# A change to a kernel

A Trainium2 kernel in Tile. Each change is traced through the code before it is run; then its result is given, and at the end why.

## The inputs

From the reference program:

~~~python
D_MODEL = 1024
BATCH = 1
SEQ = 128
DEPTH = 2
DEC_BATCH = 1
DEC_SEQ = 1024
PAST_LEN = 128
GRID_W = 64
N_HEADS = 8
N_KV_HEADS = 2
HEAD_DIM = 64
ATTN_WIDTH = N_HEADS * HEAD_DIM
KV_WIDTH = N_KV_HEADS * HEAD_DIM
CONV_WIDTH = D_MODEL // 4
CONV_GROUPS = 4
CONV_KSIZE = 31
HYENA_WIDTH = D_MODEL // 4
HYENA_ORDER = 2
HYENA_SHORT = 3
HYENA_POS_BANDS = 16
HYENA_POS_DIM = 1 + 2 * HYENA_POS_BANDS
HYENA_FILTER_HIDDEN = 64
HYENA_MIN_DECAY = math.log(1e-2) / 1.5
HYENA_MAX_DECAY = math.log(1e-2) / 0.3
MIX_WIDTH = ATTN_WIDTH + CONV_WIDTH + HYENA_WIDTH
IN_WIDTH = ATTN_WIDTH + 2 * KV_WIDTH + 2 * CONV_WIDTH + (HYENA_ORDER + 1) * HYENA_WIDTH
IN_SPLITS = (ATTN_WIDTH, ATTN_WIDTH + KV_WIDTH, ATTN_WIDTH + 2 * KV_WIDTH,
             ATTN_WIDTH + 2 * KV_WIDTH + 2 * CONV_WIDTH)
FFN_DIM = 2816
FFN_KSIZE = 3
ROPE_BASE = 10000.0
NORM_EPS = 1e-6
Q_BLOCK = 128
kernel_name = "hybrid_conv_gqa_hyena_prefix_dit_step"
~~~

The reference program's inputs, by name, type and shape:

~~~text
x_prompt: float32 [1, 128, 1024]
x_sample: float32 [1, 1024, 1024]
cache_k: float32 [1, 2, 128, 2, 64]
cache_v: float32 [1, 2, 128, 2, 64]
c: float32 [1, 1024]
c_ctx: float32 [1024]
norm1: float32 [2, 1024]
norm2: float32 [2, 1024]
w_mod: float32 [2, 1024, 6144]
b_mod: float32 [2, 6144]
w_in: float32 [2, 1024, 2048]
q_norm: float32 [2, 64]
k_norm: float32 [2, 64]
conv_dw_w: float32 [2, 31, 256]
conv_dw_b: float32 [2, 256]
conv_gn_w: float32 [2, 256]
conv_gn_b: float32 [2, 256]
conv_pw_w: float32 [2, 256, 256]
conv_pw_b: float32 [2, 256]
hy_short_w: float32 [2, 3, 768]
hy_short_b: float32 [2, 768]
hy_f_w1: float32 [2, 33, 64]
hy_f_b1: float32 [2, 64]
hy_f_w2: float32 [2, 64, 64]
hy_f_b2: float32 [2, 64]
hy_f_w3: float32 [2, 64, 1024]
hy_f_b3: float32 [2, 1024]
hy_freq: float32 [2, 64]
hy_bias: float32 [2, 2, 256]
w_o: float32 [2, 1024, 1024]
ffn_w_up: float32 [2, 1024, 5632]
ffn_dw_w: float32 [2, 3, 5632]
ffn_dw_b: float32 [2, 5632]
ffn_w_down: float32 [2, 2816, 1024]
final_norm: float32 [1024]
~~~

## The kernel

This version passes the check below. Parts that the changes do not touch are left out, as marked.

~~~python
import math
from contextlib import ExitStack
import numpy as np
import concourse.bass as bass
import concourse.tile as tile
from concourse import mybir
F32 = mybir.dt.float32
F32R = mybir.dt.float32r
AF = mybir.ActivationFunctionType
ALU = mybir.AluOpType
AX = mybir.AxisListType
DM = 1024
NP = 128
L = 1024
NT = NP + L
DEPTH = 2
EPS = 1e-6
SQH = math.sqrt(0.5)
SEG = [(0, 384), (384, 768), (768, 1152)]
PARTS = {0: [(0, 0, 128), (1, 128, 384)], 1: [(1, 384, 768)], 2: [(1, 768, 1152)]}
V_N1, V_N2, V_BMOD, V_QN, V_KN, V_CW, V_CB, V_GW, V_GB, V_PB = 0, 8, 16, 64, 65, 66, 128, 130, 132, 134
V_SW, V_SB, V_FW, V_FB, V_FN, NV = 136, 154, 160, 292, 336, 344
RESIDUES = [0, 4, 2, 6, 1, 5, 3, 7]
PAIRS = [(0, 4), (2, 6), (1, 3), (5, 7)]
MIX = [6, 7, 4, 5, 0, 1, 2, 3]
def _split(a):
    a = np.asarray(a, np.float64)
    m, e = np.frexp(a)
    hi = np.ldexp(np.round(m * 4096.0) / 4096.0, e)
    lo = a - hi
    m, e = np.frexp(lo)
    lo = np.ldexp(np.round(m * 4096.0) / 4096.0, e)
    return hi.astype(np.float32), lo.astype(np.float32)
def _constants():
# ... lines 35 to 43 left out
    def pack(mats, pairs):
        out = []
        for pr in pairs:
            h = [_split(m) for r in pr for m in mats[r]]
            out.append(np.concatenate([x[0] for x in h] + [x[1] for x in h], axis=1))
        return np.stack(out)
    c["dftf"] = pack(fwd, [(q, q + 4) for q in range(4)])
    c["dfti"] = pack(inv, PAIRS)
    o = []
    for r in range(8):
        h = [_split(m) for m in flt[r]]
        o.append(np.concatenate([x[0] for x in h] + [x[1] for x in h], axis=1))
    c["dfte"] = np.stack(o)
    th = math.pi * ((2 * k + 1) * p % 512) / 256.0
    h = [_split(m) for m in (np.cos(th), -np.sin(th))]
    hi_ = [_split(m) for m in (np.cos(th).T / NP, -np.sin(th).T / NP)]
    c["dftp"] = np.stack([np.concatenate([x[0] for x in y] + [x[1] for x in y], axis=1) for y in (h, hi_)])
    z, win = [], []
    delta = np.abs(np.linspace(math.log(1e-2) / 1.5, math.log(1e-2) / 0.3, 256, dtype=np.float32))
    for n in (NP, L):
        t = np.linspace(0.0, 1.0, n, dtype=np.float32)[:, None]
        w = np.float32(2.0 * math.pi) * np.arange(n, dtype=np.float32)[:, None] / np.float32(n)
        b = np.linspace(1e-4, 15, 16, dtype=np.float32)[None, :]
        z.append(np.concatenate([t, np.cos(b * w), np.sin(-b * w)], axis=-1).T)
        win.append(np.exp(-t * delta[None, :]))
    c["ztab"] = np.concatenate(z, axis=1).astype(np.float32)
    ws = win[1].reshape(128, 8, 256)
    c["win"] = np.concatenate([ws, win[0][:, None, :]], axis=1).astype(np.float32).reshape(128, 9 * 256)
    inv_f = np.float32(10000.0) ** (-np.arange(0, 32, 2, dtype=np.float32) / np.float32(32))
    t = np.arange(L)
# ... lines 74 to 93 left out
SEGF = [(0, 386, 0, 386), (386, 770, 386, 770), (770, 1154, 770, 1152)]
P2_TAPS, TAPS_PRIO = 6, 300
SIDE_TAPS = 10
OUT_PRIO = 100
ORDER = [([10, 11, 12, 13, 14, 15, 0, 4, 5, 1, 8, 6, 9, 7, 2, 3], 9), ([10, 11, 12, 13, 14, 15, 0, 4, 5, 1, 8, 6, 9, 7, 2, 3], 9)]
MX_LAG = 1
def MX_NOW(j, half):
    return j == 0 and half == 0
class Kern:
    def __init__(self, ctx, tc, ins, outs, dbg=None):
        self.tc, self.nc, self.i, self.o = tc, tc.nc, ins, outs
        self.dbg = dbg or {}
        self.one = ctx.enter_context(tc.tile_pool(name="one", bufs=1))
        self.wp = ctx.enter_context(tc.tile_pool(name="wp", bufs=2))
        self.sm = ctx.enter_context(tc.tile_pool(name="sm", bufs=2))
        self.dp = ctx.enter_context(tc.tile_pool(name="dp", bufs=1, space=bass.MemoryType.DRAM))
        self.pa = ctx.enter_context(tc.tile_pool(name="pa", bufs=1, space=bass.MemoryType.PSUM))
        self.n = 0
        self.kept = {}
        self.wl_eng = tc.nc.gpsimd
        self.norm_pool = (2, 5)
    def uid(self):
        self.n += 1
        return self.n
    def ring(self, ctx, name, m, t, side=None):
        r = {}
        if m:
            r["m"] = self.pool(ctx, name + "m", m, side)
        r["t"] = self.psum(ctx, name + "t", t, side)
        return r
    def psum(self, ctx, name, bufs, side=None):
        return ctx.enter_context(self.tc.tile_pool(name=name, bufs=bufs, space=bass.MemoryType.PSUM, side=side, reuse_waits="tile"))
    def use(self, r):
        self.r = r
    def stream(self, gen, r):
        while True:
            old, self.r = self.r, r
            try:
                x = next(gen, Kern)
            finally:
                self.r = old
            if x is Kern:
                return
            yield x
    def pool(self, ctx, name, bufs, side=None):
        return ctx.enter_context(self.tc.tile_pool(name=name, bufs=bufs, side=side, reuse_waits="tile"))
    def M(self, name, dt=F32):
        return self.r["m"].tile([128, 512], dt, tag="m", name=name)
    def T(self, name):
        return self.r["t"].tile([128, 512], F32, tag="t", name=name)
    def N(self, name, tag, bufs, dt=F32):
        return (self.rp if tag == "rp" else self.np).tile([128, 384], dt, tag=tag, name=name, bufs=bufs)
    def A(self, name):
        return self.pa.tile([128, 512], F32, tag="t", name=name)
    def small(self, shape, name, dt=F32, bufs=2):
        return self.sm.tile(shape, dt, tag=name, name=name, bufs=bufs)
    def dram(self, shape, name):
        return self.dp.tile(shape, F32, name=name, tag=name)
    def dump(self, name, ap, off=None):
        if name in self.dbg:
            d = self.dbg[name]
            self.nc.sync.dma_start(d if off is None else off(d), ap)
    def act(self, out, in_, f=AF.Identity, **k):
        return self.nc.scalar.activation(out, in_, f, **k)
    def tt(self, out, a, b, op, eng=None):
        return (eng or self.nc.vector).tensor_tensor(out, a, b, op=op)
    def add(self, out, a, b, eng=None):
        return self.tt(out, a, b, ALU.add, eng)
    def sub(self, out, a, b, eng=None):
        return self.tt(out, a, b, ALU.subtract, eng)
    def mul(self, out, a, b, eng=None):
        return self.tt(out, a, b, ALU.mult, eng)
    def stt(self, out, a, s, b, op0, op1, eng=None):
        return (eng or self.nc.vector).scalar_tensor_tensor(out, a, s, b, op0=op0, op1=op1)
    def soon(self):
        return self.tc.high_priority(offset=OUT_PRIO)
    def hilo(self, hi, lo, src, hi_eng="act", lo_eng=None):
        if hi_eng == "act":
            self.nc.scalar.copy(hi, src)
        else:
            hi_eng.tensor_copy(hi, src)
        self.tt(lo, src, hi.bitcast(F32), ALU.subtract, lo_eng)
    def mm(self, out, l, r, start, stop):
        self.nc.tensor.matmul(out, l, r, start=start, stop=stop)
    def mm3(self, out, lh, ll, rh, rl, start, stop):
        self.mm(out, lh, rh, start, False)
        self.mm(out, lh, rl, False, False)
        self.mm(out, ll, rh, False, stop)
    def tr(self, out, in_):
        n = in_.shape[0]
        self.nc.tensor.transpose(out, in_, self.ident[:n, :n])
    def const(self, out, name, k):
        if (name, k) in self.kept:
            self.nc.sync.dma_start(out.bitcast(F32), self.kept[name, k][:])
        else:
            self.nc.gpsimd.dma_start(out, self.i[name][k])
            d = self.kept[name, k] = self.dram(list(out.shape), f"{name}{k}r")
            self.nc.sync.dma_start(d[:], out.bitcast(F32))
    def wload(self, src):
        nc = self.nc
        raw = self.wp.tile([128, 512], F32, tag="wr", name="wraw", bufs=2)
        wh = self.wp.tile([128, 512], F32R, tag="wh", name="whi", bufs=4)
        wl = self.wp.tile([128, 512], F32R, tag="wl", name="wlo", bufs=4)
        nc.sync.dma_start(raw[:], src)
        self.hilo(wh[:], wl[:], raw[:], lo_eng=self.wl_eng)
        return wh, wl
    def wqueue(self, srcs, ahead=2, prio=0):
        q, got, pos = list(srcs), [], [0]
        def get(more=ahead):
            k = pos[0]
            pos[0] += 1
            while len(got) < min(len(q), k + 1 + more):
                with self.tc.high_priority(offset=prio):
                    got.append(self.wload(q[len(got)]))
            w, got[k] = got[k], None
            return w
        return get
    def dense(self, w, xh, xl, name, by_seg=False, order=range(8), segs=SEG, tick=None):
        ts = [self.T(name) for _ in segs]
        def part(h, wh, wl, t, a, b):
            for k in range(4):
                n = 4 * h + k
                c = order[n]
                self.mm3(t[:, : b - a], wh[:, 128 * k : 128 * k + 128], wl[:, 128 * k : 128 * k + 128],
                         xh[c][:, a:b], xl[c][:, a:b], n == 0, n == 7)
# ... lines 219 to 231 left out
    def setup(self):
        nc, i = self.nc, self.i
        cst = self.one.tile([128, 262], F32, name="cst")
# ... lines 235 to 237 left out
        self.eps = self.one.tile([128, 3], F32, name="eps")
        nc.vector.memset(self.eps[:, 0:1], EPS)
        nc.vector.memset(self.eps[:, 1:2], 64 * EPS)
        nc.vector.memset(self.eps[:, 2:3], 1.0)
        self.ones = self.eps[:, 2:3].to_broadcast([128, 64])
        cd = self.one.tile([128, 16], F32, name="cd")
        nc.sync.dma_start(cd[:], i["cond"])
        self.vec = []
        for l in range(DEPTH):
            v = self.one.tile([128, NV], F32, name=f"vec{l}")
            nc.sync.dma_start(v[:], i["vec"][l])
            self.vec.append(v)
        self.modT = [self.one.tile([128, 2, 48], F32, name=f"mod{l}") for l in range(DEPTH)]
        self.aff = [self.one.tile([128, 2, 2, 8], F32, name=f"aff{l}") for l in range(DEPTH)]
        self.cwh = [self.one.tile([128, 62], F32, name=f"cwh{l}") for l in range(DEPTH)]
        self.cws = [self.one.tile([128, 30], F32, name=f"cws{l}") for l in range(DEPTH)]
        self.gnh = [self.one.tile([128, 4], F32, name=f"gnh{l}") for l in range(DEPTH)]
        for l in range(DEPTH):
            nc.vector.tensor_scalar(self.cwh[l][:], self.vec[l][:, V_CW : V_CW + 62], 0.5, None, op0=ALU.mult)
            h = self.cwh[l][:].rearrange("p (c k) -> p c k", c=2)
            self.add(self.cws[l][:].rearrange("p (c k) -> p c k", c=2), h[:, :, 0:30:2], h[:, :, 1:31:2])
            nc.vector.tensor_scalar(self.gnh[l][:], self.vec[l][:, V_GW : V_GW + 4], 0.5, None, op0=ALU.mult)
        self.cpad = self.one.tile([128, 8, 32], F32, name="cpad")
        nc.gpsimd.memset(self.cpad[:], 0.0)
        self.act(self.cpad[:, :, 0:2], cd[:].rearrange("p (a b) -> p a b", a=8), AF.Silu)
        self.hidD = self.dram([128, NT], "hidD")
        self.khD = [self.dram([2, 4, 128, 1024], f"khD{l}") for l in range(DEPTH)]
# ... lines 265 to 273 left out
        self.kpD = self.dram([128, 128], "kpD")
# ... lines 275 to 277 left out
    def mod(self, l, b, wm, n):
        nc, m = self.nc, None
        for k0 in range(0, 8, n):
            ws = []
            for k in range(k0, k0 + n):
                w = wm.tile([128, 2048], F32, tag="wm", name="wmod")
# ... lines 284 to 290 left out
            if m is None:
                m = wm.tile([128, 512], F32, tag="modm", name="modm", bufs=1)
# ... lines 293 to 304 left out
        for which, bank, off, nv in ((0, 0, 8, V_N1), (1, 2, 32, V_N2)):
# ... lines 306 to 310 left out
    def rms_acc(self, acc, c, x, seg, eng=None):
        a, b = seg
        self.rms_add(acc[:, a:b], x[:, a:b], c == 0, eng)
    def rms_add(self, acc, x, first, eng):
        if first:
            self.act(acc, x, AF.Square)
        else:
            m = self.M("sq")[:, : x.shape[-1]]
            self.act(m, x, AF.Square)
            self.add(acc, acc, m, eng)
    def rms_of(self, acc, seg):
        nc = self.nc
        a, b = seg
        t = self.A("rms")
        for j in range(3):
            self.mm(t[:, 2 * j : 2 * j + 2], acc[:, a + 128 * j : a + 128 * j + 128], self.inv1k, True, True)
        sd = self.small([128, 3], "sd")
        self.act(sd[:], t[:, 0:6].rearrange("p (a b) -> p a b", b=2)[:, :, 0], AF.Sqrt, bias=self.eps[:, 0:1])
        rr = self.small([128, 3], "rr")
        nc.vector.reciprocal(rr[:], sd[:])
        return rr
    def rms_rows(self, rr):
        R = self.A("rmsb")
        for j in range(3):
            self.mm(R[:, 128 * j : 128 * j + 128], rr[:, j : j + 1].to_broadcast([128, 128]), self.ident, True, True)
        m = self.N("rms", "nsq", 3)
        self.nc.scalar.copy(m[:], R[:, :384])
        return m
    def norm_seg(self, l, which, x, rr, hh, hl, s):
        nc, sh, g = self.nc, 0 if which == 0 else 24, self.nc.gpsimd
        a, b = SEG[s]
        R = self.rms_rows(rr)
        for c in range(8):
            y, xc = self.N("nt", "nw", 4), x(c, a, b)
            hi, lo = hh[c][:, a:b], hl[c][:, a:b]
            AB = [(u - a, v - a, self.aff[l][:, which, cond, c : c + 1], self.modT[l][:, cond, sh + c : sh + c + 1]) for cond, u, v in PARTS[s]]
# ... lines 347 to 358 left out
        def part(h, n, t, s):
            a, b = SEG[s]
            for k in range(4):
                for n_, t_ in zip(n, t):
                    wh, wl = ws[n_][h]
                    self.mm3(t_[:, : b - a], wh[:, 128 * k : 128 * k + 128], wl[:, 128 * k : 128 * k + 128],
                             hh[4 * h + k][:, a:b], hl[4 * h + k][:, a:b], h + k == 0, h == 1 and k == 3)
        def norm(s, rr):
            self.norm_seg(l, which, x, rr, hh, hl, s)
# ... lines 368 to 391 left out
    def sums64(self, xs, t=None, n0=0):
        t = self.A("s64") if t is None else t
        n = n0
        for x in xs:
            for j in range(0, x.shape[-1], 128):
                self.mm(t[:, 2 * n : 2 * n + 2], x[:, j : j + 128], self.sel, True, True)
                n += 1
        return t[:, : 2 * n].rearrange("p (n e) -> p n e", e=2)
    def bcast64(self, r, n0, n1, name):
        R = self.A(name)
        for j in range(n0, n1):
            for u in range(2):
                self.mm(R[64 * u : 64 * u + 64, 128 * (j - n0) : 128 * (j - n0) + 128],
                        r[:, j, u : u + 1].to_broadcast([128, 64]), self.ident, True, True)
        return R
    def sin(self, y, n):
        nc = self.nc
        MAG = 12582912.0
# ... lines 410 to 419 left out
    def filter_mlp(self, fp):
        nc, i = self.nc, self.i
        z, n = fp.tile([128, NT], F32, tag="z", name="z"), fp.tile([128, 384], F32, tag="sn", name="sn")
        y = [fp.tile([128, NT], F32, tag="y0", name="y0"), z]
        hw = fp.tile([128, 259], F32, tag="hw", name="hw")
# ... lines 425 to 438 left out
    def filt_taps(self, l, o, r):
# ... lines 440 to 442 left out
        else:
            w = f.p.tile([128, 256], F32, tag="win", name="win", bufs=2)[:]
# ... lines 445 to 456 left out
        x = f.p.tile([128, 1024], F32R, tag="fe", name="eos", bufs=2)
        self.hilo(x[:, 0:512], x[:, 512:1024], eo[:])
        return x
    def filt_mat(self, p, r, bufs, keep=True):
        t = p.tile([128, 768], F32R, tag="fm", name="fmt", bufs=bufs)
        if keep:
            self.const(t[:], "dfte", r)
        else:
            self.nc.gpsimd.dma_start(t[:], self.i["dfte"][r])
        return t
    def filt(self, l, fp, eng=None, mats=None):
        nc = self.nc
        class f:
            p = fp
            hid = fp.tile([65, NT], F32, tag="fhid", name="fhid", bufs=1)
# ... lines 472 to 479 left out
        for o in range(2):
            f.w3[o] = fp.tile([65, 512], F32, tag="fw3", name="fw3", bufs=1)
# ... lines 482 to 485 left out
            f.hb[o] = fp.tile([1, 256], F32, tag="fhb", name="fhb", bufs=1)
# ... lines 487 to 490 left out
    def filt_one(self, l, o, eng):
        nc, f = self.nc, self.f
        xs = {}
        def two(name):
            t = f.p.tile([128, 1024], F32, tag="fb", name=name, bufs=7)
            return t[:, 0:512], t[:, 512:1024]
        def comp(r, c):
            x, mt = xs[r]
            t = self.T("fc")
            for half in range(2):
                m = c + half
                self.mm3(t[:, 256 * half : 256 * half + 256], mt[:, 128 * m : 128 * m + 128], mt[:, 384 + 128 * m : 512 + 128 * m],
                         x[:, 256 * half : 256 * half + 256], x[:, 512 + 256 * half : 768 + 256 * half], True, True)
            return t
        def load(r):
            xs[r] = (self.filt_taps(l, o, r), f.mats[r] if o == 0 and f.mats else self.filt_mat(f.p, r, 3 - l))
        def ahead(r):
            n = RESIDUES.index(r) + 1
            if n < 8:
                load(RESIDUES[n])
# ... lines 511 to 548 left out
        A, B = self.M("fA")[:], self.M("fB")[:]
        C, D = d1i, d3r
# ... lines 551 to 557 left out
        def v(x):
            return x.rearrange("p (c x) -> p c x", c=2)
        for n, (E, X, sc) in enumerate(((E0, O0, 1.0), (E2, O2, 1.0))):
            t = f.p.tile([128, 1024], F32, tag="fb", name="fK", bufs=7)
# ... lines 562 to 566 left out
        for n, sc in ((2, SQH), (3, -SQH)):
            t = f.p.tile([128, 1024], F32, tag="fb", name="fK", bufs=7)
# ... lines 569 to 574 left out
    def filt_prompt(self, l, o, eng=None):
        nc, f = self.nc, self.f
        x = self.filt_taps(l, o, 8)
        F = f.p.tile([128, 768], F32R, tag="fm", name="fmt", bufs=3 - l)
# ... lines 579 to 588 left out
    def H(self, name, dt=F32):
        return self.hy.tile([128, 1024], dt, tag="h", name=name)
    def short(self, l, m, ts):
        nc, v = self.nc, self.vec[l]
        raw = self.hs.tile([128, 1156], F32, tag="raw", name="raw", bufs=1)
# ... lines 594 to 601 left out
        z = self.hs.tile([128, 1156], F32, tag="zs", name="zs", bufs=3)
# ... lines 603 to 608 left out
    def to_tokens(self, zz, ra, rb):
        t = self.T("tok")
        for u, r in enumerate((ra, rb)):
            for c in range(2):
                self.tr(t[:, 256 * u + 128 * c : 256 * u + 128 * c + 128], zz[c][:, 129 + r : 1153 : 8])
        return t
    def to_tokens_p(self, zz):
        t = self.T("tokp")
        for c in range(2):
            self.tr(t[:, 128 * c : 128 * c + 128], zz[c][:, 0:128])
        return t
    def hy_v(self, zz):
        self.u = {}
        for q in (0, 2, 1, 3):
            t = self.to_tokens(zz, q, q + 4)
            x = self.H("u", F32R)
            self.hilo(x[:, 0:512], x[:, 512:1024], t[:])
            for n, r in enumerate((q, q + 4)):
                self.u[r] = (x[:, 256 * n : 256 * n + 256], x[:, 512 + 256 * n : 768 + 256 * n])
        t = self.to_tokens_p(zz)
        self.up = self.hq.tile([128, 512], F32R, tag="up", name="up", bufs=1)
        self.hilo(self.up[:, 0:256], self.up[:, 256:512], t[:, 0:256])
    def hy_g1(self, zz):
        nc = self.nc
        t = self.to_tokens_p(zz)
        g = self.M("g1")
        nc.scalar.copy(g[:, :256], t[:, :256])
        nc.sync.dma_start(self.g1D[4, :, :256], g[:, :256])
        for n, (ra, rb) in enumerate(PAIRS):
            t = self.to_tokens(zz, ra, rb)
            g = self.M("g1")
            nc.scalar.copy(g[:], t[:])
            nc.sync.dma_start(self.g1D[n], g[:])
            yield
    def load_g1(self, n):
        g = self.hq.tile([128, 512], F32, tag="g1", name="g1l", bufs=1)
        w = 512 if n < 4 else 256
        self.nc.sync.dma_start(g[:, :w], self.g1D[n, :, :w])
        return g[:, :w]
    def hy_prompt(self, l, o):
        nc = self.nc
        FG = self.hq.tile([128, 1024], F32R, tag="fm", name="pmat", bufs=2)
        for n in range(2):
            self.const(FG[:, 512 * n : 512 * n + 512], "dftp", n)
        F, G = FG[:, 0:512], FG[:, 512:1024]
        X = self.T("xp")
# ... lines 655 to 657 left out
        K = self.hq.tile([128, 1024], F32, tag="kh", name="khatp", bufs=2)
# ... lines 659 to 661 left out
        def v(x):
            return x.rearrange("p (c x) -> p c x", c=2)
        K = v(K[:, :512])
# ... lines 665 to 676 left out
    def hy_conv(self, l, o, mid):
        nc = self.nc
        def v2(x):
            return x.rearrange("p (c x) -> p c x", c=2)
        def sw(x):
            return v2(x)[:, ::-1, :]
        def v4(t):
            return t[:].rearrange("p (n x) -> p n x", n=4)
        def two(name):
            t = self.H(name)
            return t[:, 0:512], t[:, 512:1024]
        def part(F, n, r):
            t = self.T("ft")
            uh, ul = self.u[r]
            for c in range(2):
                j = 128 * (2 * n + c)
                self.mm3(t[:, 256 * c : 256 * c + 256], F[:, j : j + 128], F[:, 512 + j : 640 + j], uh, ul, True, True)
            return t
        def sd(q):
            F = self.hq.tile([128, 1024], F32R, tag="fm", name="fmat", bufs=2)
            self.const(F[:], "dftf", q)
            a = part(F, 0, q)
            m = self.M("ta")
            nc.scalar.copy(m[:], a[:])
            b = part(F, 1, q + 4)
            s, d = two("sd")
            self.add(s, m[:], b[:])
            self.sub(d, m[:], b[:])
            return s, d
# ... lines 706 to 722 left out
        A, C, B, D = (t[:, 256 * k : 256 * k + 256] for k in range(4))
# ... lines 724 to 727 left out
        J, K_ = two("jk")
# ... lines 729 to 733 left out
        Y = []
        for n in range(4):
            X = self.H("X")
# ... lines 737 to 747 left out
            K = self.hq.tile([128, 1024], F32, tag="kh", name="khat", bufs=2)
            nc.sync.dma_start(K[:], self.khD[l][o, n])
            def kb(c):
                return K[:, 512 * c : 512 * c + 512].unsqueeze(1).to_broadcast([128, 2, 512])
# ... lines 752 to 777 left out
        V, W = two("vw")
# ... lines 779 to 793 left out
        for n in range(4):
            Z = self.H("Z")
# ... lines 796 to 808 left out
            F = self.hq.tile([128, 1024], F32R, tag="fm", name="imat", bufs=2)
# ... lines 810 to 817 left out
    def hyena(self, l, za, zb):
# ... lines 819 to 821 left out
        def mid0():
            t = self.hy_prompt(l, 0)
            m = self.M("u2p")
            self.mul(m[:, 0:256], t[:, 0:256], self.load_g1(4))
            self.up = self.hq.tile([128, 512], F32R, tag="up", name="up", bufs=1)
            self.hilo(self.up[:, 0:256], self.up[:, 256:512], m[:, 0:256])
# ... lines 828 to 841 left out
        def mid1():
            for c in range(2):
                g = self.hs.tile([128, 1156], F32, tag="zs", name="g2", bufs=3)
                nc.sync.dma_start(g[:, :1153], self.g2D[c])
                g2.append(g)
                out.append(self.hs.tile([128, NT], F32, tag="zs" if c else "raw", name="hyo", bufs=3 if c else 1))
# ... lines 848 to 870 left out
    def mix_out(self, l, c, x, a, b):
        nc = self.nc
        for p in range(0, b - a, 512):
            n = min(512, b - a - p)
            h, lo = self.M("mh", F32R), self.M("ml", F32R)
            self.hilo(h[:, :n], lo[:, :n], x[:, p : p + n])
            nc.sync.dma_start(self.mixD[l][0, c, :, a + p : a + p + n], h[:, :n].bitcast(F32))
            nc.sync.dma_start(self.mixD[l][1, c, :, a + p : a + p + n], lo[:, :n].bitcast(F32))
        self.dump(f"mix{l}", x, lambda d: d[:, c, a:b])
# ... lines 880 to 892 left out
    def normed(self, l, ts, w, scale, eps, done, dst):
# ... lines 894 to 910 left out
        for s in range(3):
            R = self.bcast64(sd, 3 * s, 3 * s + 3, "nr")
# ... lines 913 to 918 left out
    def do_q(self, l, j, ts):
        return self.normed(l, ts, self.vec[l][:, V_QN : V_QN + 1], 1.0, self.eps[:, 1:2],
                           lambda x: self.nc.sync.dma_start(self.qpD[j], x), lambda p, a, b: self.qD[j, p, :, a:b])
    def do_k(self, l, ts):
        nc = self.nc
        def done(x):
            nc.sync.dma_start(self.kpD[:], x)
            nc.sync.dma_start(self.o["nk"][l], x)
        yield from self.normed(l, ts, self.vec[l][:, V_KN : V_KN + 1], 1.0 / 64, self.eps[:, 0:1], done, lambda p, a, b: self.kD[p, :, a:b])
        m, hi, lo = self.N("ck", "rp", 4), self.N("ckh", "rp", 4, F32R), self.N("ckl", "rp", 4, F32R)
        nc.sync.dma_start(m[:, :128], self.i["ckT"][l])
        self.hilo(hi[:, :128], lo[:, :128], m[:, :128])
        nc.sync.dma_start(self.kD[0, :, L:NT], hi[:, :128].bitcast(F32))
        nc.sync.dma_start(self.kD[1, :, L:NT], lo[:, :128].bitcast(F32))
    def do_v(self, l, ts):
        nc = self.nc
        ms = []
        for s in range(3):
            with self.soon():
                m = self.N("vraw", "nw", 4)
                nc.scalar.copy(m[:], ts[s][:, :384])
# ... lines 940 to 957 left out
    def do_gate(self, ts):
        ms = []
        for t in ts:
            with self.soon():
                m = self.N("th", "nw", 4)
                self.act(m[:], t[:, :384], AF.Tanh, scale=0.5)
            ms.append(m)
        return ms
    def do_glu(self, l, c, th, ta):
        for s, (a, b) in enumerate(SEG):
            with self.soon():
                self.stt(th[s][:], th[s][:], 1.0, ta[s][:, :384], ALU.add, ALU.mult)
            self.nc.sync.dma_start(self.uD[c, :, a:b], th[s][:])
    def open_short(self):
        self.hctx = ExitStack()
        self.hs = self.pool(self.hctx, f"hs{self.uid()}", 1, "right")
    def phase1(self, l, x, pre):
        nc = self.nc
        with ExitStack() as ctx:
            with self.tc.high_priority(offset=P4_PRIO[0] + 40):
                self.np = self.pool(ctx, f"np{l}", 1)
                hp = self.pool(ctx, f"h{l}", 8)
                hh = [hp.tile([128, NT], F32R, tag="hh", name="hh") for _ in range(8)]
                hl = [hp.tile([128, NT], F32R, tag="hl", name="hl") for _ in range(8)]
            self.wl_eng = nc.vector
            self.rp = self.pool(ctx, f"rp{l}", 1)
            main = self.ring(ctx, f"p{l}", 2, 4)
# ... lines 985 to 990 left out
            def tick(n):
                next(post, None)
                if n % 3 < 2 and bg is not None:
                    next(bg, None)
            for k, m in enumerate(order):
# ... lines 996 to 1001 left out
                if m == 11:
# ... lines 1003 to 1007 left out
                    self.cs = cp.tile([128, 2 * L], F32, tag="cs", name="cs")
# ... lines 1009 to 1050 left out
    def open_attention(self, l):
        nc = self.nc
        self.actx = ctx = ExitStack()
        self.sp = self.psum(ctx, f"S{l}", 1, "right")
        kp = self.pool(ctx, f"kv{l}", 1, "right")
        self.K1, self.K2 = [], []
        for g in range(2):
            r = slice(64 * g, 64 * g + 64)
            t = kp.tile([128, NT], F32R, tag=f"ka{g}", name="k1")
            nc.gpsimd.dma_start(t[0:64, :].bitcast(F32), self.kD[0, r, :])
            nc.gpsimd.dma_start(t[64:128, :].bitcast(F32), self.kD[1, r, :])
            self.K1.append(t)
            t = kp.tile([66, NT], F32R, tag=f"kb{g}", name="k2")
            nc.gpsimd.memset(t[64:66, :].bitcast(F32), 1.0)
            nc.gpsimd.dma_start(t[0:64, :].bitcast(F32), self.kD[0, r, :])
            self.K2.append(t)
        self.qp = kp
        self.cp = self.pool(ctx, f"cv{l}", 1, "right")
    def phase2(self, l, mods):
        nc = self.nc
        with ExitStack() as ctx:
            tp = self.pool(ctx, f"tp{l}", 1)
            self.ap = self.pool(ctx, f"at{l}", 1)
            kp = self.pool(ctx, f"v{l}", 1)
            main = {"m": self.pool(ctx, f"g{l}", 5), "t": self.pa}
            side = {"m": self.pool(ctx, f"gc{l}", 3), "t": self.pa}
# ... lines 1077 to 1079 left out
            V = self.V = kp.tile([128, 18, 64], F32, tag="v", name="vt")
            nc.sync.dma_start(V[:, 0:16, :], self.vD[:].rearrange("p a b e -> p (a b) e"))
            nc.sync.dma_start(V[:, 16:18, :], self.i["cv"][l].rearrange("p (b e) -> p b e", b=2))
            bgs = [self.stream(self.prompt_attention(l, kp), side), self.stream(self.tapped_conv(l, tp, self.cp), side)]
            if mods is not None:
                bgs.append(self.stream(mods(wm), side))
# ... lines 1086 to 1090 left out
    def prompt_attention(self, l, kp):
        nc = self.nc
        KP = []
        for g in range(2):
            t = kp.tile([128, 128], F32, tag=f"kp{g}", name="kpt")
            for u in range(2):
                nc.sync.dma_start(t[64 * u : 64 * u + 64, :], self.kpD[64 * g : 64 * g + 64, :])
            KP.append(t)
        VP = kp.tile([128, 128], F32, tag="vp", name="vpt")
        nc.sync.dma_start(VP[:], self.vpD[:])
        for j in range(4):
            g = j // 2
            qp, P = self.M("qp"), self.M("pp")
            nc.sync.dma_start(qp[:, :128], self.qpD[j])
            rs = self.small([128, 2], "prs")
            for hd in range(2):
                r = slice(64 * hd, 64 * hd + 64)
                t = self.T("sp")
                self.mm(t[:, :128], qp[r, :128], KP[g][r, :], True, True)
                nb = self.small([128, 1], "pnb")
                nc.vector.tensor_reduce(nb[:], t[:, :128], op=ALU.max, axis=AX.X)
                nc.vector.tensor_scalar(nb[:], nb[:], -1.0, None, op0=ALU.mult)
                self.act(P[:, 128 * hd : 128 * hd + 128], t[:, :128], AF.Exp, bias=nb[:], accum_out=rs[:, hd : hd + 1])
            nc.vector.reciprocal(rs[:], rs[:])
            yield
            for hd in range(2):
                p = P[:, 128 * hd : 128 * hd + 128]
                nc.vector.tensor_scalar(p, p, rs[:, hd : hd + 1], None, op0=ALU.mult)
            t = self.T("ppt")
            for hd in range(2):
                self.tr(t[:, 128 * hd : 128 * hd + 128], P[:, 128 * hd : 128 * hd + 128])
            m = self.M("ppm")
            nc.scalar.copy(m[:, :256], t[:, :256])
            t = self.T("avp")
            for hd in range(2):
                self.mm(t[64 * hd : 64 * hd + 64, :128], VP[:, 64 * g : 64 * g + 64], m[:, 128 * hd : 128 * hd + 128], True, True)
            if self.dbg:
                x = self.M("dbg")
# ... lines 1129 to 1132 left out
    def maxes(self, j):
        nc, g, Q = self.nc, j // 2, []
        for u in range(2):
            r = slice(64 * u, 64 * u + 64)
            a = self.qp.tile([128, L], F32R, tag="q1", name="q1", bufs=4)
            b = self.qp.tile([66, L], F32R, tag="q2", name="q2", bufs=4)
# ... lines 1139 to 1144 left out
        def put(b, half, n):
            t = self.sp.tile([128, 512], F32, tag="S", name="mxt", bufs=3)
            for k in range(4):
                self.tr(t[0:2, 128 * k : 128 * k + 128], n[:, k, :].bitcast(F32))
            nc.scalar.copy(b[64:66, 512 * half : 512 * half + 512], t[0:2, :])
        for half in range(2):
            for a, b in Q:
                m3 = self.small([128, 4, 3], "mx3")
                for k in range(4):
                    i = 512 * half + 128 * k
                    for s in range(3):
                        S = self.sp.tile([128, 512], F32, tag="S", name="S", bufs=3)
                        self.mm(S[:, :384], a[:, i : i + 128], self.K1[g][:, 384 * s : 384 * s + 384], True, True)
                        nc.vector.tensor_reduce(m3[:, k, s : s + 1], S[:, :384], op=ALU.max, axis=AX.X)
                    if k == MX_LAG and tail:
                        put(*tail)
                        tail = None
                    if k == 3:
                        mx, n = self.small([128, 4], "mx"), self.small([128, 4, 2], "nmx", F32R)
                        nc.vector.tensor_reduce(mx[:], m3[:], op=ALU.max, axis=AX.X)
                        nc.vector.tensor_scalar(n[:, :, 0], mx[:], -1.0, None, op0=ALU.mult)
                        self.stt(n[:, :, 1], mx[:], -1.0, n[:, :, 0].bitcast(F32), ALU.mult, ALU.subtract)
                        tail = b, half, n
                        if MX_NOW(j, half):
                            put(*tail)
# ... lines 1170 to 1174 left out
    def attention(self, l, bgs):
        nc, ap, K1, K2, V = self.nc, self.ap, self.K1, self.K2, self.V
        pend, acc, fins, part, held = [], {}, [], [], {}
        def gather(j, half, c, P):
            k = c % 2
            if c < 2:
                held[k] = P
            elif j == 3 and half == 1 and c == 8:
                part.append(P)
            else:
                if c < 4:
                    part.append(ap.tile([128, 1024], F32, tag=f"e{k}", name="es", bufs=1))
                self.add(part[k][:], held[k][:] if c < 4 else part[k][:], P[:], None if k else nc.gpsimd)
        def drain(n):
            while len(pend) > n:
                j, half, c, P = pend.pop(0)
                g = j // 2
                if c == 0:
                    acc[0] = [self.sq.tile([128, 512], F32, tag=f"av{u}", name=n) for u, n in enumerate(("av", "avs"))]
                o, sm = acc[0]
                for u in range(2):
                    self.mm(o[64 * u : 64 * u + 64, :], V[:, 2 * c + g, :], P[:, 512 * u : 512 * u + 512], c == 0, c == 8)
                if c == 8:
                    fins.append(self.finish(l, j, half, acc[0], list(part), j == 3 and half == 1))
                    part.clear()
        Q = self.first
        for j in range(4):
            g = j // 2
            cur, mg, nxt = Q, self.maxes(j + 1) if j < 3 else iter(()), None
            for half in range(2):
                for c in range(9):
                    S = self.sq.tile([128, 2, 512], F32, tag="st", name="st")
                    for k, (K, n) in enumerate(((K1[g], 128), (K2[g], 66))):
                        for u in range(2):
                            self.mm(S[:, u, :], K[:n, 128 * c : 128 * c + 128], cur[u][k][:n, 512 * half : 512 * half + 512], k == 0, k == 1)
                    P = ap.tile([128, 1024], F32, tag="p", name="p", bufs=5)
                    self.act(P[:], S[:].rearrange("p a b -> p (a b)"), AF.Exp)
                    nxt = next(mg, nxt)
                    pend.append((j, half, c, P))
# ... lines 1214 to 1220 left out
            Q = nxt
# ... lines 1222 to 1227 left out
    def finish(self, l, j, half, av, part, last):
        nc = self.nc
        O, S = self.M("av"), self.M("sums")
        nc.scalar.copy(O[:], av[0][:])
        for n, x in enumerate(part):
            for u in range(2):
                self.mm(av[1][64 * u : 64 * u + 64, :], self.ones, x[:, 512 * u : 512 * u + 512], n == 0, n == len(part) - 1)
        nc.scalar.copy(S[:], av[1][:])
        if last:
            t = self.T("rs")
            for k in range(4):
                self.mm(t[:, 2 * k : 2 * k + 2], S[:, 128 * k : 128 * k + 128], self.sel4, True, True)
            rr = self.small([128, 4, 2], "rs")
            nc.vector.reciprocal(rr[:], t[:, 0:8].rearrange("p (k u) -> p k u", u=2))
            R = self.bcast64(rr, 0, 4, "orr")
        else:
            d, e = self.dram([2, 512], f"sums{l}{j}{half}"), self.dram([2, 512], f"sumr{l}{j}{half}")
            nc.sync.dma_start(d[:], S[0:128:64, :])
            n = self.small([128, 8], "ns")
            nc.sync.dma_start(n[:], d[:].rearrange("u (p e) -> (u p) e", e=8))
            yield
            yield
            nc.vector.reciprocal(n[:], n[:])
            nc.sync.dma_start(e[:].rearrange("u (p e) -> (u p) e", e=8), n[:])
            R = self.M("orr")
# ... lines 1253 to 1259 left out
    def taps(self, l, tp):
        nc, v, w = self.nc, self.vec[l], self.cwh[l]
        n = 584
        for c in range(2):
            U = tp.tile([128, 1198], F32, tag="cu", name="cu", bufs=1)
            for p, q in ((0, 15), (143, 158), (1182, 1198)):
                nc.gpsimd.memset(U[:, p:q], 0.0)
            nc.sync.dma_start(U[:, 15:143], self.uD[c, :, 0:128])
            nc.sync.dma_start(U[:, 158:1182], self.uD[c, :, 128:NT])
            e, d = U[:].rearrange("p (m u) -> p u m", u=2)[:, 0, :], U[:].rearrange("p (m u) -> p u m", u=2)[:, 1, :]
            D = tp.tile([128, 598], F32, tag="cd2", name="cd2", bufs=1)
            O = tp.tile([128, 1168], F32, tag="ca", name="ca", bufs=1)
            y0, y1 = O[:].rearrange("p (m u) -> p u m", u=2)[:, 0, :], O[:].rearrange("p (m u) -> p u m", u=2)[:, 1, :]
            h = w[:, 31 * c : 31 * c + 31]
            def low():
                return self.tc.high_priority(offset=-TAPS_PRIO)
            with low():
                self.sub(D[:], e[:, 1:599], d[:, 0:598])
                self.sub(e[:, 0:599], e[:, 0:599], d[:, 0:599])
            yield
            Z = None
            for k in range(16 - SIDE_TAPS, 16):
                y = tp.tile([128, n], F32, tag="cz" if Z is None else "cy", name="cz", bufs=1 if Z is None else 2)
                self.act(y[:], e[:, k : k + n], AF.Copy, scale=h[:, 2 * k : 2 * k + 1])
                if Z is None:
                    Z = y
                else:
                    self.add(Z[:], Z[:], y[:], nc.gpsimd)
            for k in range(16):
                with low():
                    s = h[:, 30:31] if k == 15 else self.cws[l][:, 15 * c + k : 15 * c + k + 1]
                    if k == 0:
                        nc.vector.tensor_scalar(y0, d[:, 0:n], s, v[:, V_CB + c : V_CB + c + 1], op0=ALU.mult, op1=ALU.add)
                    else:
                        self.stt(y0, d[:, k : k + n], s, y0, ALU.mult, ALU.add)
                yield
            for k in range(15):
                with low():
                    self.stt(y1, D[:, k : k + n], h[:, 2 * k + 1 : 2 * k + 2], y1 if k else y0, ALU.mult, ALU.add)
                yield
            for k in range(16 - SIDE_TAPS):
                with low():
                    self.stt(y0, e[:, k : k + n], h[:, 2 * k : 2 * k + 1], y0, ALU.mult, ALU.add)
                yield
            if Z is not None:
# ... lines 1305 to 1308 left out
    def tapped_conv(self, l, tp, cp):
        for n, _ in enumerate(self.taps(l, tp)):
            if n % P2_TAPS == 0:
                yield
        yield from self.conv(l, cp)
    def conv(self, l, cp):
        nc, v, h = self.nc, self.vec[l], self.gnh[l]
        def tile(name, tag, bufs=2, dt=F32):
            return cp.tile([128, 384], dt, tag=tag, name=name, bufs=bufs)
        wh, wl = self.wload(self.i["pw"][l])
        sd, ds = self.small([128, 18, 2], "csd", bufs=1), []
        for s, (a, b) in enumerate(SEG):
            for c in range(2):
                d = tile("cd", "cd", 6)
                nc.sync.dma_start(d[:], self.cD[c, :, a:b])
                t = self.T("mu")
                self.mm(t[:, :384], self.blk, d[:], True, True)
                self.sub(d[:], d[:], t[:, :384])
                q = tile("csq", "csq")
                self.act(q[:], d[:], AF.Square)
                ds.append(d)
                yield
                n = 3 * len(ds) - 3
                nc.vector.tensor_copy(sd[:, n : n + 3, :], self.sums64([q]))
                yield
        self.act(sd[:], sd[:], AF.Sqrt, scale=1.0 / 64, bias=self.eps[:, 0:1])
        nc.vector.reciprocal(sd[:], sd[:])
        yield
        for s, (a, b) in enumerate(SEG):
            xs = []
            for c in range(2):
                d, q, n = ds[2 * s + c], tile("csq", "csq"), 6 * s + 3 * c
                R = self.bcast64(sd, n, n + 3, "cr")
# ... lines 1342 to 1357 left out
    def phase3(self, l, bgf):
# ... lines 1359 to 1361 left out
        x = self.x = [xp.tile([128, NT], F32, tag=f"x{c}", name="xt") for c in range(8)]
        self.acc = xp.tile([128, NT], F32, tag="acc", name="acc")
        with ExitStack() as ctx:
# ... lines 1365 to 1367 left out
            for c in (3, 6, 7, 4, 5, 0, 1, 2):
                mp = self.pool(ctx, f"mix{l}{c}", 1, "right")
                mh[c], ml[c] = (mp.tile([128, NT], F32R, tag=t, name=t) for t in ("mh", "ml"))
# ... lines 1371 to 1390 left out
    def free_x(self):
        self.xs.close()
    def phase4(self, l):
        nc, v, x = self.nc, self.vec[l], self.x
        with ExitStack() as ctx:
            with self.tc.high_priority(offset=P3_PRIO[0] + 40):
                self.np = self.pool(ctx, f"np4{l}", 1)
                hp = self.pool(ctx, f"f{l}", 8)
                hh = [hp.tile([128, NT], F32R, tag="hh", name="hh") for _ in range(8)]
                hl = [hp.tile([128, NT], F32R, tag="hl", name="hl") for _ in range(8)]
# ... lines 1401 to 1403 left out
            pd = [fp.tile([128, 1156], F32, tag=f"pd{k}", name="pd") for k in range(2)]
# ... lines 1405 to 1419 left out
            for kind, c in order:
                if kind == "u":
                    last, us = c == 21, []
                    g = [fp.tile([128, 1154], F32R, tag=t, name=t, bufs=3) for t in ("gh", "gl")]
                    for n, m in enumerate((c + 22, c)):
                        u = fp.tile([128, 1154], F32, tag="u", name="fu", bufs=3)
# ... lines 1426 to 1446 left out
    def up_in(self, p, ts, segs):
        for t, (a, b) in zip(ts, segs):
            for u, v, o in ((a, min(b, 128), 1), (max(a, 128), b, 2)):
                if u < v:
                    self.nc.scalar.copy(p[:, u + o : v + o], t[:, u - a : v - a])
    def up_out(self, l, m, n, p, us, a, b, g):
        v, f = self.vec[l], V_FW + 3 * m
        u = us[n][:, a:b]
        self.act(u, p[:, a + 1 : b + 1], AF.Identity, scale=v[:, f + 1 : f + 2], bias=v[:, V_FB + m : V_FB + m + 1])
        self.stt(u, p[:, a:b], v[:, f : f + 1], u, ALU.mult, ALU.add)
        self.stt(u, p[:, a + 2 : b + 2], v[:, f + 2 : f + 3], u, ALU.mult, ALU.add)
        if n == 0:
            self.act(u, u, AF.Silu)
        else:
            y = us[0][:, a:b]
            self.mul(y, y, u)
            self.hilo(g[0][:, a:b], g[1][:, a:b], y)
    def down(self, l, w, k, segs, gg, last):
        x = self.x
        for mm in range(2):
# ... lines 1467 to 1483 left out
    def final(self):
        v = self.vec[0]
        with ExitStack() as ctx:
            with self.tc.high_priority(offset=FIN_PRIO[0] + 40):
                self.np = self.pool(ctx, "npf", 1)
            for s, (a, b) in enumerate(SEG):
                with self.tc.high_priority(offset=FIN_PRIO[s]):
                    rr = self.rms_of(self.acc, (a, b))
                with self.tc.high_priority(offset=FIN_PRIO[s] - 30 if s < 2 else 0):
                    R = self.rms_rows(rr)
# ... lines 1494 to 1503 left out
    def run(self):
        nc = self.nc
        self.setup()
        def x0(c, a, b):
            m = self.N("x0", "rp", 4)
            nc.sync.dma_start(m[:, : b - a], self.i["xT"][:, c, a:b])
            return m[:, : b - a]
# ... lines 1511 to 1514 left out
        self.acc = fp.tile([128, NT], F32, tag="acc", name="acc")
        with ExitStack() as ctx:
# ... lines 1517 to 1520 left out
            mats["win"] = dp.tile([128, 9 * 256], F32, tag="win", name="wins")
# ... lines 1522 to 1526 left out
            def sums(c, segs):
                for a, b in segs:
                    t = xr.tile([128, 384], F32, tag="x", name="xr")
                    nc.sync.dma_start(t[:], self.i["xT"][:, c, a:b])
                    self.rms_add(self.acc[:, a:b], t[:], c == 0, nc.gpsimd)
# ... lines 1532 to 1540 left out
        def mods0(wm):
            for l, b in ((0, 1), (0, 2), (1, 0)):
                yield from self.mod(l, b, wm, 2)
        def mods1(wm):
            for b in (1, 2):
                yield from self.mod(1, b, wm, 2)
# ... lines 1547 to 1558 left out
    def cols(v):
        return v.reshape(-1, 128).T
# ... lines 1561 to 1581 left out
    def pieces(w, m):
        return w.reshape(DEPTH, 2, 4, 128, m, 128).transpose(0, 4, 1, 3, 2, 5).reshape(DEPTH, m, 2, 128, 512)
# ... lines 1584 to 1601 left out
_OUTS = {"y": (128, 8, NT), "nk": (DEPTH, 128, 128), "nv": (DEPTH, 128, 128)}
def _unpack(r):
    y = r["y"].transpose(2, 1, 0).reshape(NT, DM)
    nk = r["nk"].reshape(DEPTH, 2, 64, 128).transpose(0, 3, 1, 2)[None]
    nv = r["nv"].reshape(DEPTH, 2, 64, 128).transpose(0, 3, 1, 2)[None]
    f = np.ascontiguousarray
    return f(y[None, :NP]), f(y[None, NP:]), f(nk), f(nv)
def build(tc, ins, outs, dbg=None):
    with ExitStack() as ctx:
        Kern(ctx, tc, ins, outs, dbg).run()
def kernel(**inputs):
    import concourse.bacc as _bacc
    import concourse.tile as _tile
    from concourse.bass_utils import run_bass_kernel_spmd as _run
    arrays = {f"in_{k}": v for k, v in _pack(inputs).items()}
    nc = _bacc.Bacc("TRN2", target_bir_lowering=False, num_devices=1)
    ins = {k[3:]: nc.dram_tensor(k, v.shape, F32, kind="ExternalInput").ap() for k, v in arrays.items()}
    outs = {k: nc.dram_tensor(f"out_{k}", s, F32, kind="ExternalOutput").ap() for k, s in _OUTS.items()}
    with _tile.TileContext(nc, schedule_with_timeline_sim=True) as tc:
        build(tc, ins, outs)
    r = _run(nc, [arrays], core_ids=[0])
    return _unpack({k: r.results[0][f"out_{k}"] for k in _OUTS})
~~~

## The check

Each version is built for the chip and then run in the instruction-level simulator with its race detector on. The run must end, and the outputs must be finite and agree with the reference within bounds. A version can fail by a data race, a semaphore race, a deadlock, NaN or inf, wrong values, a read of memory that it has not written, or a refusal by the build. The simulator fills memory that was never written with NaN and refuses most reads of bytes that still belong to an earlier tile. Tile gives a tile its slot at its first write; tiles of one tag take their slots in the order in which the code first writes them, while other ready work may be reordered; a deadlock over slots is found when the kernel is built. The race detector takes semaphore waits and drains, with what follows from them, as order. Queue order serves between TensorE's matmuls and transposes, except in the row-tile case below; on another engine it does not order a compute instruction's write after an earlier compute instruction's read, whatever the distance. It also counts as data races, when nothing orders them, two engines on one PSUM bank and 32-partition quadrant, reads included; two matmuls from different row tiles of one tiling mode into one bank and quadrant; and two Pool instructions in which different Q7 cores both read or both write the same 16 partitions, the cores being counted from each operand's start partition. A wait on an engine's compute instruction covers its earlier compute instructions. Most reads of SBUF or PSUM bytes last written under another tensor's name are refused, padding included.

## Change 1, to the kernel above

~~~diff
--- before.py
+++ after.py
@@ -96,7 +96,7 @@
 SIDE_TAPS = 10
 OUT_PRIO = 100
 ORDER = [([10, 11, 12, 13, 14, 15, 0, 4, 5, 1, 8, 6, 9, 7, 2, 3], 9), ([10, 11, 12, 13, 14, 15, 0, 4, 5, 1, 8, 6, 9, 7, 2, 3], 9)]
-MX_LAG = 1
+MX_LAG = 2
 def MX_NOW(j, half):
     return j == 0 and half == 0
 class Kern:
@@ -1103,19 +1103,23 @@
             qp, P = self.M("qp"), self.M("pp")
             nc.sync.dma_start(qp[:, :128], self.qpD[j])
             rs = self.small([128, 2], "prs")
+            yield
+            t = self.T("sp")
             for hd in range(2):
                 r = slice(64 * hd, 64 * hd + 64)
-                t = self.T("sp")
-                self.mm(t[:, :128], qp[r, :128], KP[g][r, :], True, True)
-                nb = self.small([128, 1], "pnb")
-                nc.vector.tensor_reduce(nb[:], t[:, :128], op=ALU.max, axis=AX.X)
+                self.mm(t[:, 128 * hd : 128 * hd + 128], qp[r, :128], KP[g][r, :], True, True)
+            with self.soon():
+                nb = self.small([128, 2], "pnb")
+                nc.vector.tensor_reduce(nb[:], t[:, :256].rearrange("p (a b) -> p a b", a=2), op=ALU.max, axis=AX.X)
                 nc.vector.tensor_scalar(nb[:], nb[:], -1.0, None, op0=ALU.mult)
-                self.act(P[:, 128 * hd : 128 * hd + 128], t[:, :128], AF.Exp, bias=nb[:], accum_out=rs[:, hd : hd + 1])
-            nc.vector.reciprocal(rs[:], rs[:])
-            yield
-            for hd in range(2):
-                p = P[:, 128 * hd : 128 * hd + 128]
-                nc.vector.tensor_scalar(p, p, rs[:, hd : hd + 1], None, op0=ALU.mult)
+                for hd in range(2):
+                    self.act(P[:, 128 * hd : 128 * hd + 128], t[:, 128 * hd : 128 * hd + 128], AF.Exp, bias=nb[:, hd : hd + 1], accum_out=rs[:, hd : hd + 1])
+                nc.vector.reciprocal(rs[:], rs[:])
+                for hd in range(2):
+                    p = P[:, 128 * hd : 128 * hd + 128]
+                    nc.vector.tensor_scalar(p, p, rs[:, hd : hd + 1], None, op0=ALU.mult)
+            yield
+            yield
             t = self.T("ppt")
             for hd in range(2):
                 self.tr(t[:, 128 * hd : 128 * hd + 128], P[:, 128 * hd : 128 * hd + 128])
@@ -1161,9 +1165,10 @@
                         tail = None
                     if k == 3:
                         mx, n = self.small([128, 4], "mx"), self.small([128, 4, 2], "nmx", F32R)
-                        nc.vector.tensor_reduce(mx[:], m3[:], op=ALU.max, axis=AX.X)
-                        nc.vector.tensor_scalar(n[:, :, 0], mx[:], -1.0, None, op0=ALU.mult)
-                        self.stt(n[:, :, 1], mx[:], -1.0, n[:, :, 0].bitcast(F32), ALU.mult, ALU.subtract)
+                        with self.soon():
+                            nc.vector.tensor_reduce(mx[:], m3[:], op=ALU.max, axis=AX.X)
+                            nc.vector.tensor_scalar(n[:, :, 0], mx[:], -1.0, None, op0=ALU.mult)
+                            self.stt(n[:, :, 1], mx[:], -1.0, n[:, :, 0].bitcast(F32), ALU.mult, ALU.subtract)
                         tail = b, half, n
                         if MX_NOW(j, half):
                             put(*tail)
~~~

### Trace

1. The hunks, in order.
- Hunk 1: `MX_LAG` goes from 1 to 2; it moves the `put(*tail)` call in `maxes` from k=1 to k=2. Touches PSUM tag "S" (bufs=3), `nmx` (bufs=2), rows 64:66 of `b`.
- Hunk 2, `prompt_attention`: a `yield` after the `qp` load; `t = self.T("sp")` leaves the `hd` loop, so both score matmuls write one PSUM tile at columns 0:128 and 128:256; `nb` becomes [128, 2] with one reduce over a [128, 2, 128] view; both Exp calls, the reciprocal and the scaling run under `self.soon()`; two yields follow.
- Hunk 3, `maxes`: the three VectorE instructions at `k == 3` are wrapped in `self.soon()`; priority only.

2. Hunk 1, run by hand. The loop is `for half`, `for a, b in Q`, `for k in range(4)`. Trip (half 0, u 0): `tail` is set at k=3. Trip (half 0, u 1): k=0 and k=1 each take three "S" tiles, k=2 takes three more, then `if k == MX_LAG and tail: put(*tail)` fires and sets `tail = None`; k=3 sets the new tail. Is a tail ever overwritten before it is put? 2 is below 3, so the put precedes the overwrite on every trip. On the last trip (half 1, u 1) the tail set at k=3 remains as before; the lines that flush it are left out.

3. Slots for hunk 1. `nmx` has two slots: the old `n` is read by the transposes of `put` at k=2, and the new `n` is first written at k=3, so at most two are live. The tile `mxt` takes an "S" slot after the three S tiles of k=2; each S is released by its `tensor_reduce`, which needs only its own matmul. `mxt` is released by `nc.scalar.copy(b[64:66, ...], t[0:2, :])`. No cycle over slots forms from these lines. Where `maxes` yields relative to the use of `nxt` in `attention` is left out.

4. Hunk 2, the PSUM tile. In `phase2`, `side = {"m": ..., "t": self.pa}`, and `T` returns `self.r["t"].tile([128, 512], F32, tag="t", name=name)`. 512 fp32 values are 2048 bytes per partition, which is one bank. So `t` is one bank, and both heads now land in it.

5. The two matmuls for j=0, g=0.
- hd=0: `r = slice(0, 64)`; stationary `qp[0:64, :128]`, moving `KP[0][0:64, :]`; K=64, M=128, N=128; output `t[:, 0:128]`, partitions 0 to 127.
- hd=1: `r = slice(64, 128)`; stationary `qp[64:128, :128]`, moving `KP[0][64:128, :]`; output `t[:, 128:256]`, partitions 0 to 127.
The Trainium skill, "TensorE: Matmul & The Clock Gate", states that the row position of a tile is the partition at which the two operands start in SBUF. The first matmul therefore sits at row 0 and the second at row 64, both 64 rows deep: two row tiles of one tiling mode. Both write all four quadrants of the same bank.

6. Does anything order the second matmul after the first? In the passing code each head took its own `self.T("sp")` from `self.pa`, opened with `bufs=1`. The tile of hd=1 got the slot only after the reduce and the Exp of hd=0 had read the tile of hd=0, and those readers waited on the first matmul. That chain of waits went away with the hoisted line. Now the loop holds only `r = ...` and `self.mm(...)`. The second matmul reads `qp` and `KP[g]`, both written by DMAs that depend on nothing the first matmul does, and its columns 128:256 are disjoint from 0:128, so no data dependency joins them. What remains is TensorE queue order, and the check excludes queue order across row tiles. The Trainium skill, "PSUM — Partial Sum Buffer", states that different row tiles may not use one bank at the same time, that software must keep them apart, and that such a pair was measured to raise the collision error. No printed line puts a wait between the two. This pair matches the check's listed race, first at j=0, and again at j=1, 2 and 3 with `KP[0]`, `KP[1]`, `KP[1]`.

7. Is this the same shape as the `avp` pair below, which also shares a tile? There the operands `VP[:, 64 * g : 64 * g + 64]` and `m[:, ...]` start at partition 0 with K=128, and the outputs `t[64 * hd : 64 * hd + 64, :128]` lie in quadrants 0 to 1 and 2 to 3. Those are column tiles on disjoint quadrants, a different case that lends no cover to step 6.

8. Written-bits. Both matmuls carry `True, True`. The second start clears the bits of the whole bank but leaves the data of columns 0:128, and nothing accumulates there afterwards. The values would stand.

9. Operands and reads. The reduce reads `t[:, :256]` as [128, 2, 128] along `AX.X` into `nb` [128, 2]: one PSUM input, every column written by the two matmuls. `nb[:, hd : hd + 1]` is a [128, 1] fp32 bias in SBUF, written by the reduce and negated in place. `rs[:, 0:1]` and `rs[:, 1:2]` are written through `accum_out` before `reciprocal(rs[:], rs[:])` reads them. VectorE and ScalarE on the bank: each Exp needs `nb`, which follows the reduce, so the two engines are ordered by that dependency. The arithmetic per head equals the old one.

10. The new yields. `qp` is written by its DMA before the first yield and holds one of three slots of the side "m" pool until the matmuls; `P` takes a second at the first Exp and holds it across the last two yields until the transposes; `ppm` comes after `qp` is free. `t` is allocated, written and fully read between two yields, so the single `pa` slot is not held across one. Whether the other side streams can fill the pool in between depends on the driver of `bgs` and on parts of `mod` and `conv`, which are left out; the printed part of `conv` takes no "m" tile.

11. Hunk 3 changes priority alone; `mx` reads `m3`, fully written over k=0 to 3 and s=0 to 2, and `n` follows `mx` by data dependency.

12. Weighing. The row-tile pair of step 6 has no ordering wait in the code on any schedule, and it is met at the first prompt head pair in `phase2` of layer 0. A slot deadlock from the yields or from the later `put` would show earlier, at build, but the printed lines show no cycle, so it ranks as merely possible. The forecast is a data race on the PSUM bank of `sp` between the matmuls of hd=0 and hd=1.

Verdict before the run: it fails with a data race (chance of passing: 5 in 100).

### Result

The version failed with a data race.

~~~text
PsumBankConflict: PSUM bank conflict (core 0): PE WRITE(sp_4310) and the earlier PE WRITE(sp_4310) both use PSUM bank 0, partitions 0-31, and nothing orders them: the earlier instruction is PE instruction #1892 and engine PE is only synchronized with PE instructions through #1884. PSUM collision: two Tensor Engine matmuls from different row tiles (stationary operands at SBUF partitions 0 and 64, tiling mode 64x128) write the same PSUM bank quadrant (partitions 0-127 and 0-127) without ordering. The PE array runs different row tiles of one tiling mode concurrently; on trn2 this is NRT error 1004 (PSUM_COLLISION) at 4 or more fp32 columns per matmul and silently wrong sums at 1-2 columns.
Prior Instruction I-4311 :  PE Matmult wait:S[DVE_49]>=620 out=[dt.float32@sp_4310_set:[[512, 128], [1, 128]]] in=[dt.float32@kpt_4267_set:[[128, 64], [1, 128]], dt.float32@qp_4275_set:[[512, 64], [1, 128]]] start_tensor_calc=True stop_tensor_calc=True tile_size=(64, 128) tile_position=(0, 0)  update:S[PE_49]++1
Current Instruction I-4312 :  PE Matmult wait:S[DMAHW6_49]>=496 out=[dt.float32@sp_4310_set+128:[[512, 128], [1, 128]]] in=[dt.float32@kpt_4267_set+8192:[[128, 64], [1, 128]], dt.float32@qp_4275_set+32768:[[512, 64], [1, 128]]] start_tensor_calc=True stop_tensor_calc=True tile_size=(64, 128) tile_position=(64, 0)  update:S[PE_49]++1
~~~

## Trying a fix

Step 6 of the trace found this fault. PE instructions I-4311 (`hd=0`) and I-4312 (`hd=1`), at tile positions (0, 0) and (64, 0), write `sp_4310` in bank 0. I-4312 is PE instruction-ordered only through #1884, short of #1892. Each head needs its own `T("sp")` again.

~~~diff
--- before.py
+++ after.py
@@ -1105,14 +1105,14 @@
             rs = self.small([128, 2], "prs")
             yield
-            t = self.T("sp")
             for hd in range(2):
                 r = slice(64 * hd, 64 * hd + 64)
-                self.mm(t[:, 128 * hd : 128 * hd + 128], qp[r, :128], KP[g][r, :], True, True)
+                t = self.T("sp")
+                self.mm(t[:, :128], qp[r, :128], KP[g][r, :], True, True)
+                with self.soon():
+                    nb = self.small([128, 1], "pnb")
+                    nc.vector.tensor_reduce(nb[:], t[:, :128], op=ALU.max, axis=AX.X)
+                    nc.vector.tensor_scalar(nb[:], nb[:], -1.0, None, op0=ALU.mult)
+                    self.act(P[:, 128 * hd : 128 * hd + 128], t[:, :128], AF.Exp, bias=nb[:], accum_out=rs[:, hd : hd + 1])
             with self.soon():
-                nb = self.small([128, 2], "pnb")
-                nc.vector.tensor_reduce(nb[:], t[:, :256].rearrange("p (a b) -> p a b", a=2), op=ALU.max, axis=AX.X)
-                nc.vector.tensor_scalar(nb[:], nb[:], -1.0, None, op0=ALU.mult)
-                for hd in range(2):
-                    self.act(P[:, 128 * hd : 128 * hd + 128], t[:, 128 * hd : 128 * hd + 128], AF.Exp, bias=nb[:, hd : hd + 1], accum_out=rs[:, hd : hd + 1])
                 nc.vector.reciprocal(rs[:], rs[:])
                 for hd in range(2):
~~~

With `pa` opened at `bufs=1`, the `hd=1` tile waits for the reduce and Exp of `hd=0`, which waited for the first matmul, so the row tiles are ordered. PSUM still uses one bank here, and `P` and `qp` take the same side slots as in the failing version, which did build. The remaining risk is a slot cycle under the altered priorities, or a second fault in the later `put` whose flush is left out; both look small. Chance of passing: 88 in 100.

The patched version passed the check.

The run confirms that the failing pair is ordered and that the new yields, priorities and `MX_LAG = 2` pass together, none tested alone; it was not run on a chip. The patch cures the fault, giving up the shared score tile, the single two-head reduce and any overlap of the two score matmuls. "Each head needs its own `T("sp")` again" is too strong: a wait between the matmuls would also serve.

## Why change 1 failed

The deciding rule stands in the check and in the Trainium skill, "PSUM — Partial Sum Buffer": different row tiles of one tiling mode may not write one bank and quadrant together, and software must order them.

In the original kernel a separate `T("sp")` per head from `pa` with `bufs=1` protected these lines, through the slot wait on the first head's readers.

A chip would be harmed (not run): message and skill agree on error 1004 from 4 columns up, and these write 128.

The trace in hindsight. The forecast was right, and by the right cause. Step 6 decided it, on the row positions from step 5, which the message confirms.

Step 2 passes over `MX_NOW`: for j=0 and half 0 the tail is also put at k=3, at once, and whether it is then cleared stands in left-out lines, so the put at k=2 of the next trip is not certain there. It does not bear on the failure.

Steps 2, 3 and 10 left matters open on left-out lines: the flush of the last tail, the yields of `maxes`, and the driver of `bgs`. The build found no slot deadlock, since the run reached the matmuls, and the patched version keeps `MX_LAG = 2`, the yields and the priorities, so those doubts are settled for the simulator. The message does not name the trip; j=0, as step 6 said, is likely.

To carry over. When a change puts several matmuls into one PSUM bank, compare the start partitions of their operands. If they sit in different row tiles of one tiling mode and write the same bank and quadrant, disjoint columns and TensorE queue order do not separate them.
